# A change to a kernel

A Trainium2 kernel in raw Bass. Each change is traced through the code before it is run; then its result is given, and at the end why.

## The inputs

From the reference program:

~~~python
D_MODEL = 1024
BATCH = 1
SEQ = 512
DEPTH = 2
GRID_W = 64
CTX_LEN = 256
EPS = 1e-6
F_MIN = 1e-6
A_HEAD_DIM = 128
A_HEADS = D_MODEL // (2 * A_HEAD_DIM)
A_WIDTH = A_HEADS * A_HEAD_DIM
HGRN_CHUNK = 64
B_GROUPS = 4
B_WIDTH = D_MODEL - A_WIDTH
B_GROUP_DIM = B_WIDTH // B_GROUPS
B_CHUNK = 128
EV_IN = 5 * A_WIDTH + 2 * B_WIDTH
C_WIDTH = D_MODEL // 4
C_GROUPS = 4
C_GROUP_DIM = C_WIDTH // C_GROUPS
MLA_V_DIM = 128
MLA_HEADS = (D_MODEL - C_WIDTH) // MLA_V_DIM
MLA_NOPE = 128
MLA_ROPE = 64
MLA_QK = MLA_NOPE + MLA_ROPE
Q_LORA = 384
KV_LORA = 256
OD_IN = C_WIDTH + Q_LORA + KV_LORA + MLA_ROPE
ROPE_THETA = 10000.0
ATTN_BLOCK = 128
D_FF = 2816
CONV_W = 3
DEPTH_2 = 1
DN_HEADS = 8
DN_DK = 128
DN_DV = 128
DN_QK_WIDTH = DN_HEADS * DN_DK
DN_WIDTH = DN_HEADS * DN_DV
CONV_K = 4
CHUNK = 64
DIL_CONFIGS = ((128, 1), (512, 4), (2048, 16))
HEADS_PER_GROUP = 4
ATTN_HEADS = HEADS_PER_GROUP * len(DIL_CONFIGS)
ATTN_HEAD_DIM = 64
N_IN = sum(IN_SPLITS)
def setup_inputs(seed=0):
    out = dict(first_inputs(seed))
    for name, value in second_inputs(seed + 1).items():
        if name != "x":
            out[name + "_2"] = value
    return out
def setup_inputs(seed=0):
    import zlib
    import numpy as np
    out = dict(_drawn_inputs(seed))
    spreads = {}
    factors = {'ctx': 6.292,
     'norm_mix_w': 7.522,
     'norm_ffn_w': 6.319,
     'ev_onorm_w': 8.0,
     'ev_vnorm_w': 8.0,
     'ev_bs': 3.466,
     'od_qa_norm_w': 8.0,
     'od_w_qb': 2.769,
     'od_kva_norm_w': 8.0,
     'od_q_norm_w': 8.0,
     'od_k_norm_w': 8.0,
     'ffn_conv_b': 8.0,
     'norm_w_2': 7.359,
     'ada_b_2': 8.0,
     'a_log_2': 2.986,
     'dn_norm_w_2': 8.0,
     'final_norm_w_2': 2.781}
    for name, (base, spread) in spreads.items():
        noise = np.random.default_rng([zlib.crc32(name.encode()), seed]).standard_normal(out[name].shape)
        drawn = base * np.exp(spread * noise) if base else spread * noise
        out[name] = jnp.asarray(drawn.astype(out[name].dtype))
    for name, factor in factors.items():
        out[name] = (out[name] * factor).astype(out[name].dtype)
    return out
~~~

## The kernel

This version passes the check below. Parts that the changes do not touch are left out, as marked.

~~~python
import concourse.bass as bass
from concourse import mybir
from contextlib import ExitStack
import itertools
F32 = mybir.dt.float32
F32R = mybir.dt.float32r
ALU = mybir.AluOpType
ACT = mybir.ActivationFunctionType
AX = mybir.AxisListType
P = 128
D = 1024
DT = D // P
CTX = 256
LAT = 512
# ... lines 15 to 36 left out
        self.rstd = self.keep("rstd", [P, TOK])
    def keep(self, name, shape, dt=F32):
# ... lines 39 to 42 left out
        for _ in range(n):
# ... lines 44 to 55 left out
def even(n, a, b):
    return [a + (k + 0.5) * (b - a) / n for k in range(n)]
def merged(*times):
    turns = [(at, t) for t, own in enumerate(times) for at in own]
    return [t for _, t in sorted(turns)]
def weave(order, *programs):
    for t in order:
        next(programs[t], None)
    for program_ in programs:
        for _ in program_:
            pass
class Side:
    def __init__(self, K, c, name, w_t, w_first, first, n, rows, scratch, bias, mod, buffers=None):
# ... lines 69 to 77 left out
        self.loaded = [loaded0, loaded1]
# ... lines 79 to 105 left out
    def __init__(self, K, name, hi, lo, x, segs, scales, waits):
        self.K, self.hi, self.lo, self.x, self.segs, self.scales, self.waits = K, hi, lo, x, segs, scales, waits
        self.first = [self.PAIR + a - segs[0][0] for a, b, scale, shift in segs]
        self.pair_at = [0] + ([self.PAIR + TOK] if len(segs) > 1 else [])
        self.one_more, self.ready, self.shift_hi, self.hi_done, self.lo_done = K.signals(
            name, "one_more scale_ready shift_hi hi_done lo_done")
# ... lines 112 to 115 left out
        pair, last, half = self.PAIR, self.first[-1], T // 2
# ... lines 117 to 124 left out
        order = [seg[3] for seg in self.segs] if len(self.segs) > 1 else [self.segs[0][3]] * 2
# ... lines 126 to 128 left out
        for wait in self.waits:
# ... lines 130 to 163 left out
    def __init__(self, K, c, name, w, n, kt, rhs_hi, rhs_lo, t0, T, on_act, on_dve, nxt, extra="", side=None,
                 rms_of=None, acc=None, after=None, split_turn=1, parts=1, then=1, ready=None, scaled=None,
                 makes=None, square=None, rms_ps=None, low_on_pool=False, low_turns=None, first_split=False):
        nc = K.nc
        self.K, self.name, self.w, self.n, self.kt, self.T, self.t0 = K, name, w, n, kt, T, t0
        self.nxt, self.side, self.rms_of, self.after, self.parts = nxt, side, rms_of, after, parts
# ... lines 170 to 172 left out
        self.given_acc, self.scaled, self.makes, self.low_on_pool = acc, scaled, makes, low_on_pool
# ... lines 174 to 182 left out
        self.mm_done, self.free, self.more = names[0], names[1:a + 1], names[a + 1:]
# ... lines 184 to 194 left out
        self.slots = (n + 1) * kt
# ... lines 196 to 198 left out
        self.then = then if nxt is not None else 0
        K.split_ahead = self.then
        K.tiles += n
    def out(self, i):
        out = self.acc[i % len(self.acc)]
        if self.scaled is None:
            return out
        return out[:, 0:self.T] if self.scaled.pair_last(self.T) else out[:, Scaled.PAIR:]
    def shift(self, i):
        at = self.T if self.scaled.pair_last(self.T) else 0
        return self.acc[i % len(self.acc)][:, at:at + Scaled.PAIR]
    def freed(self, i):
        return self.free[i % len(self.acc)], i // len(self.acc) + 1
    def took(self, last, i):
        last.then_inc(self.freed(i)[0], 1)
# ... lines 214 to 241 left out
        K, n = self.K, self.n
# ... lines 243 to 248 left out
        for _ in range(self.slots):
            yield
    def act(self, act):
        K, nc = self.K, self.K.nc
# ... lines 253 to 289 left out
        K, nc = self.K, self.K.nc
# ... lines 291 to 302 left out
        K, nc = self.K, self.K.nc
# ... lines 304 to 343 left out
        K, nc = self.K, self.K.nc
# ... lines 345 to 405 left out
def product(K, name, w, n, kt, rhs_hi, rhs_lo, t0, T, on_act, on_dve, nxt, extra="", side=None, rms_of=None,
            busy=0):
# ... lines 408 to 430 left out
def copy_out(K, dst, func, others=()):
    def take(act, f, i):
        act.wait_ge(f.mm_done, i + 1)
        f.took(K.nc.scalar.activation(dst[:, i, :], f.out(i), others[i] if i in others else func), i)
    return [(0, take)]
# ... lines 436 to 444 left out
def model_norm(K, name, x, t0, T, mods, hi=None, lo=None, plain=None, work=None,
               rows=None, given=True):
    nc = K.nc
    Q = 2
    pieces = [(s, s + Q) for s in range(0, DT, Q)]
# ... lines 450 to 452 left out
        rstd = K.rstd[:, t0:t0 + T]
        ps = c.enter_context(nc.psum_tensor(f"{name}_ps", [P, 1024], F32))
        squared, total, logged, rooted, scaled, hi_done, rows_in = K.signals(
            name, "squared total logged rooted scaled hi_done rows_in")
# ... lines 457 to 523 left out
        last = g.K.nc.scalar.activation(dst[:, a:b], dst[:, a:b], ACT.Identity, bias=g.K.shift[:, i % 2, v:v + 1])
    last.then_inc(signal, 1)
def times_roots(g, dve, dst, i):
    K, nc = g.K, g.K.nc
# ... lines 528 to 533 left out
    def take(dve, g, i):
        if i >= 2:
            dve.wait_ge(g.more[0], i - 1)
        times_roots(g, dve, dst[:, i, :], i)
# ... lines 538 to 541 left out
    def __init__(self, K, name, hi, lo, work, x, a, b, scale, shift, roots, plan):
        self.K, self.hi, self.lo, self.work, self.x, self.a, self.b = K, hi, lo, work, x, a, b
        self.scale, self.shift, self.roots, self.plan = scale, shift, roots, plan
        self.rooted_out, self.hi_out, self.lo_out = K.signals(name, "rooted_out hi_out lo_out")
# ... lines 546 to 569 left out
        self.K, self.T, self.conv_w, self.conv_b = K, T, conv_w, conv_b
# ... lines 571 to 573 left out
        self.flows = []
# ... lines 575 to 701 left out
    def __init__(self, nc, name):
        self.nc, self.name, self.base = nc, name, nc.sbuf_base
    def at(self, n, offset, shape, dt=F32):
# ... lines 705 to 712 left out
    def __init__(self, K, c, lb_cols):
        self.nc, self.lb_cols = K.nc, lb_cols
        self.lb = c.enter_context(K.nc.sbuf_tensor("gf_lb", [P, 5, 2 * A_HEADS], F32))
        self.up, self.e_done, self.p_inv, self.p_done, self.lb_done, self.ready = K.signals(
            "gf", "logits_up e_done p_inv p_done lb_done one_minus")
    def act(self, act):
        act.wait_ge(self.up, 1)
        self.nc.scalar.activation(self.lb[:, 1, :], self.lb[:, 0, :], ACT.Exp).then_inc(self.e_done, 1)
# ... lines 721 to 737 left out
        self.K, self.A, self.x, self.cols, self.mod, self.scale = K, A, x, cols, mod, scale
        self.c, self.bias, self.norm_w = col("c"), col("ada_b0"), col("norm_mix0")
        self.h_hi, self.h_lo, self.raw, self.square, self.weights, self.rows = h_hi, h_lo, raw, square, weights, rows
# ... lines 741 to 750 left out
        K.split_ahead = 2
    def sp(self, sp):
        K, A = self.K, self.A
        def ada(g, pieces=range(4)):
# ... lines 755 to 771 left out
        K, nc, x = self.K, self.nc, self.x
# ... lines 773 to 799 left out
        rstd = K.rstd[:, :]
# ... lines 801 to 803 left out
        nc.scalar.activation(rstd, self.rms_ps, ACT.Ln, bias=K.eps[:, 0:1], scale=1.0 / D).then_inc(self.logged, 1)
        act.wait_ge(self.logged, 1)
        nc.scalar.activation(rstd, rstd, ACT.Exp, scale=-0.5).then_inc(self.rooted, 1)
# ... lines 807 to 816 left out
        K, nc, x, mod = self.K, self.nc, self.x, self.mod
# ... lines 818 to 867 left out
        K, nc = self.K, self.nc
# ... lines 869 to 916 left out
        acc = [c.enter_context(nc.psum_tensor(f"qvz_acc{j}", [P, 1024], F32)) for j in range(2)]
# ... lines 918 to 922 left out
        scaled, floored, turned, v_back = K.signals("pj", "scaled floored turned v_back")
        def take(act, f, i):
            act.wait_ge(f.mm_done, i + 1)
            dst, func = ((q, ACT.Silu), (v, ACT.Copy), (z, ACT.Sigmoid), (z, ACT.Sigmoid))[i // H]
            f.took(nc.scalar.activation(dst[:, i - H * min(i // H, 2), :], f.out(i), func), i)
            if i == 0:
                bounds.act(act)
# ... lines 930 to 968 left out
        order = merged(even(flow.slots, 0, flow.slots),
                       even(2 * n_chunks, (2 * H + 1) * DT, (4 * H - 1) * DT))
# ... lines 971 to 996 left out
        self.K, self.q, self.v, self.z, self.masks_in = K, q, v, z, masks_in
# ... lines 998 to 1003 left out
        self.masks = masks
        U32 = mybir.dt.uint32
        self.mask = [[masks[:, d, l * LATE:(l + 1) * LATE].bitcast(U32) for l in range(NL)]
                     + [masks[:, d, NL * LATE:NL * LATE + CHUNK].bitcast(U32)] for d in range(2)]
        self.rel = [taken(f"rel{d}", NL + 3, work) for d in range(2)]
        self.k, self.S, self.state = ([taken(f"{n}{d}", 1, work)[:, 0, :] for d in range(2)]
                                      for n in ("k", "S", "state"))
        self.kt = taken("kt", 1, work)[:, 0, :]
        self.eb_end = [c.enter_context(nc.sbuf_tensor(f"gl_eb_end{d}", [P, H], F32)) for d in range(2)]
        bank = [c.enter_context(nc.psum_tensor(f"gl_bank{m}", [P, 512], F32)) for m in range(4)]
        self.ps_s, self.ps_u, self.ps_o = bank[0:2], bank[2], bank[3]
# ... lines 1015 to 1052 left out
    def sp(self, sp):
        sp.dma_start(self.masks, self.masks_in).then_inc(self.loaded, 16)
# ... lines 1055 to 1187 left out
        def take(n):
            if self.earlier(n) is not None:
                return
            act.wait_ge(self.o_done, n + 1)
            nc.scalar.activation(self.of_z(n), self.heads(self.ps_o[:, :]), ACT.Copy).then_inc(self.o_taken, 1)
# ... lines 1193 to 1197 left out
        def value(n, h):
            return self.v[:, h, self.at(n)]
# ... lines 1200 to 1256 left out
    TURNS = 12
    def __init__(self, K, c, ws_in, bs_in, weights, out, work, taken):
        nc = self.nc = K.nc
        self.K, self.out, self.weights, self.ws_in, self.bs_in = K, out, weights, ws_in, bs_in
# ... lines 1261 to 1281 left out
        for part in range(2):
# ... lines 1283 to 1291 left out
        at, _, width = f.banks[part]
# ... lines 1293 to 1298 left out
        for part in range(2):
# ... lines 1300 to 1303 left out
    def sp(self, sp):
        sp.dma_start(self.ws, self.ws_in).then_inc(self.loaded, 16)
        sp.dma_start(self.bs, self.bs_in).then_inc(self.loaded, 16)
    def act(self, act, f):
        nc, K, H = self.nc, self.K, self.HALF
# ... lines 1309 to 1336 left out
        nc, K, H = self.nc, self.K, self.HALF
# ... lines 1338 to 1395 left out
        at = {"x": 0, "rest": 0}
# ... lines 1397 to 1401 left out
        masks = K.rstd[:, :].rearrange("p (d t) -> p d t", d=2)
        gl = Recurrence(K, c, q, v, z, masks, A["gla_masks"].rearrange("p (d t) -> p d t", d=2), None, taken)
        cm = ChunkMix(K, c, A["ws_t"], A["bs"], weights, y_mlp, None, taken)
        acc = [c.enter_context(nc.psum_tensor(f"uv_acc{j}", [P, 512], F32)) for j in range(3)]
# ... lines 1406 to 1426 left out
        order = merged(flow_times, even(flow_g.slots, flow.n * tile, (flow.n + flow_g.n + 1) * tile),
                       gl.times(0, 8, 14.3), mix_times)
# ... lines 1429 to 1450 left out
    def __init__(self, K, c, o, weights, y_mlp, x, x_in, x_back, sq, roots, hi, lo):
        nc = self.nc = K.nc
        self.K, self.o, self.weights, self.y_mlp, self.x, self.x_in, self.x_back = K, o, weights, y_mlp, x, x_in, x_back
        self.sq, self.roots, self.hi, self.lo = sq, roots, hi, lo
        self.ps = None
        (self.squared, self.total, self.logged, self.rooted, self.normed, self.gated, self.hi_done,
         self.mlp_hi, self.o_split, self.mlp_split, self.front) = K.signals(
             "gr", "squared total logged rooted normed gated hi_done mlp_hi o_split mlp_split front")
# ... lines 1459 to 1465 left out
    def sp(self, sp):
        sp.dma_start(self.x[:, 0:4, :], self.x_in[:, 0:4, :]).then_inc(self.front, 16)
# ... lines 1468 to 1676 left out
    def __init__(self, widths):
        self.at, self.width = {}, 0
        for name, width in widths:
            self.at[name] = (self.width, width)
            self.width += width
# ... lines 1682 to 1738 left out
    def __init__(self, K, name, parts_after=1):
        self.K, self.nc, self.name, self.parts_after = K, K.nc, name, parts_after
        (self.squared, self.total, self.logged, self.rooted, self.normed, self.hi_done, self.split) = K.signals(
            name, "squared total logged rooted normed hi_done split")
# ... lines 1743 to 1747 left out
    def width(self, j):
        return self.jobs[j][0][0].shape[1]
# ... lines 1750 to 1835 left out
    def sp(self, sp):
        sp.dma_start(self.fc[:, :], self.dft_c).then_inc(self.loaded, 16)
        sp.dma_start(self.ft, self.dft_t).then_inc(self.loaded, 16)
# ... lines 1839 to 1877 left out
    def dve(self, dve):
        for _ in range(3 * self.NT):
            yield
        for f in range(2):
            dve.wait_ge(self.hi_done, f + 1)
            self.nc.vector.tensor_tensor(self.lo[:, f, :], self.ps_y[:, :], self.hi[:, f, :].bitcast(F32),
                                         ALU.subtract).then_inc(self.lo_done, 1)
            for _ in range(self.NT if f == 0 else 2):
                yield
class Rotate:
    TURNS = 3
    def __init__(self, K, c, jobs, table, swap):
        nc = self.nc = K.nc
        self.jobs, self.table, self.swap = jobs, table, swap
        self.tab = c.enter_context(nc.sbuf_tensor("ro_tab", [P, 2, LAT], F32))
        self.sw = c.enter_context(nc.sbuf_tensor("ro_sw", [P, P], F32))
        self.other = c.enter_context(nc.sbuf_tensor("ro_other", [P, LAT], F32))
        self.ps = c.enter_context(nc.psum_tensor("ro_ps", [P, 512], F32))
        self.loaded, self.swapped, self.by_sin, self.by_cos, self.done = K.signals(
            "ro", "loaded swapped by_sin by_cos done")
    def sp(self, sp):
        sp.dma_start(self.tab[:, :, :], self.table).then_inc(self.loaded, 16)
        sp.dma_start(self.sw[:, :], self.swap).then_inc(self.loaded, 16)
# ... lines 1901 to 1937 left out
    def take(self, act, i, p):
        m = i * self.parts + p
        act.wait_ge(self.mm_done, m + 1)
        if m == 0:
            act.wait_ge(*self.dst_free)
        self.took(self.K.nc.scalar.activation(self.dst(p, i), self.out(m)[:, 0:self.width], ACT.Copy), m)
# ... lines 1944 to 1972 left out
        def sb(n, shape):
            return c.enter_context(nc.sbuf_tensor("la_" + n, shape, F32))
# ... lines 1975 to 2079 left out
def layer1(K, nc, A, x, col, mods, scale2, od, y_hi, y_lo):
    with ExitStack() as odd:
        def sb(n, shape, dt=F32, where=odd):
            return where.enter_context(nc.sbuf_tensor("od_s_" + n, shape, dt))
# ... lines 2084 to 2093 left out
        with ExitStack() as c:
# ... lines 2095 to 2126 left out
            times = even(3, 0.1, 0.7 * step) + even(3, 0.7 * step, 1.6 * step)
# ... lines 2128 to 2177 left out
def late(K, nc, A, x, col, mods, scale2, mod2, y_hi, y_lo):
# ... lines 2179 to 2184 left out
    h_hi, h_lo = (E.at(f"h_{part}", h_at + m * DT * W * 4, [P, DT, W], F32R) for m, part in enumerate(("hi", "lo")))
# ... lines 2186 to 2190 left out
    with ExitStack() as c:
        acc = [c.enter_context(nc.psum_tensor(f"late_acc{j}", [P, 1024], F32)) for j in range(2)]
        rms_ps = c.enter_context(nc.psum_tensor("late_rms_ps", [P, 1024], F32))
# ... lines 2194 to 2207 left out
        at, times = 0.0, []
        flows = [oo] + ff.flows
# ... lines 2210 to 2265 left out
DN_HEADS = 8
NG = 2
GH = DN_HEADS // NG
DN_SCALE = float(P) ** -0.5
class NormPieces:
    def __init__(self, K, name, x, scale, norm_w, mod_scale, shift, work, hi, lo):
        self.K, self.nc, self.x, self.scale, self.norm_w, self.mod_scale = K, K.nc, x, scale, norm_w, mod_scale
        self.shift, self.work, self.hi, self.lo = shift, work, hi, lo
        self.ready, self.scaled, self.hi_done, self.lo_done = K.signals(name, "ready scaled hi_done lo_done")
    def waits(self):
        return [[(self.lo_done, k + 1)] for k in range(DT)]
    def act(self, act):
        for k in range(DT):
            act.wait_ge(self.scaled, k + 1)
            self.nc.scalar.activation(self.hi[:, k, :], self.work[:, k, :], ACT.Identity,
                                      bias=self.shift[:, k:k + 1]).then_inc(self.hi_done, 1)
# ... lines 2282 to 2298 left out
class Projections:
    HEADS = 24
    def __init__(self, K, c, w, h_hi, h_lo, ab, dst, z_first, taps_w, a_log, dt_bias, by_token, nxt, ready):
# ... lines 2302 to 2304 left out
        def sb(n, shape):
            return c.enter_context(nc.sbuf_tensor("dq_" + n, shape, F32))
# ... lines 2307 to 2309 left out
        acc = [c.enter_context(nc.psum_tensor(f"dq_acc{j}", [P, LAT], F32)) for j in range(2)]
# ... lines 2311 to 2323 left out
    Q = 4
    def take(self, act, f, i):
# ... lines 2326 to 2508 left out
BLOCK = 32
JOINS = (64, 128)
def delta_rule(K, qkv, by_token, spare, cst, joins, make_flow):
    nc = K.nc
    H, W, NB = DN_HEADS, GH * P, P // BLOCK
    TURNS = LAT // CHUNK
    HALVES = TURNS * NG
    with ExitStack() as c:
        def sb(n, shape):
            return c.enter_context(nc.sbuf_tensor("dr_" + n, shape, F32))
        upto, after, upto_scaled = cst[:, 0, :], cst[:, 1, :], cst[:, 2, :]
# ... lines 2520 to 2522 left out
        low, attn, part, X, XT, kend, state = (
# ... lines 2524 to 2537 left out
        flow = make_flow(c, [c.enter_context(nc.psum_tensor("dr_acc", [P, LAT], F32))[:, :], bank[1][0]])
# ... lines 2539 to 2575 left out
        def gather(eng, e, b, signal):
            heads = slice(e * HEADS // 2, (e + 1) * HEADS // 2)
            eng.dma_start(b_in[b * HEADS + heads.start:b * HEADS + heads.stop], out_blocks[heads, b]).then_inc(signal, 16)
        def in_order(own_pieces):
# ... lines 2580 to 2582 left out
            def begin(m):
# ... lines 2584 to 2698 left out
        slots = (even(with_low, 3.0, made_low) + even(with_begin, made_low, begun)
# ... lines 2700 to 2703 left out
        with K.block() as block:
# ... lines 2705 to 2717 left out
            def _(act):
# ... lines 2719 to 2727 left out
                def send(e):
                    half = HALVES * GH // 2
# ... lines 2730 to 2790 left out
                def out(G, s):
                    act.wait_ge(o_full[G], s + 1)
                    nc.scalar.activation(src(0, G, s), v3(bank[G][2]), ACT.Copy).then_inc(o_out[G], 1)
# ... lines 2794 to 2798 left out
            def _(dve):
# ... lines 2800 to 2823 left out
                def solve(G, s, j):
# ... lines 2825 to 2830 left out
                    shape = [P, j + 1, BLOCK - 1 - j]
# ... lines 2832 to 2855 left out
                def keys(G, s):
# ... lines 2857 to 2921 left out
            def _(pe):
# ... lines 2923 to 2977 left out
                def keys_turn(G, s):
# ... lines 2979 to 2982 left out
                    else:
                        pe.wait_ge(low_exp[1], TURNS)
# ... lines 2985 to 2991 left out
                def product5(G, s):
                    pe.wait_ge(part_in[G], 2 * s + 1)
                    pe.wait_ge(x_in[G], s + 1)
                    if s or G:
                        pe.wait_ge(kend_in[1 - G], earlier(G, s))
                        if s == 0:
                            pe.wait_ge(*flow.freed(flow.n - 2))
                    else:
                        pe.wait_ge(low_exp[0], TURNS)
                    each_head(bank[G][0], lambda h: part[:, G, hc(h)], lambda h: X[:, G, hc(h)], p5_full[G])
                def change5(G, s):
# ... lines 3003 to 3009 left out
                    else:
                        pe.wait_ge(lowt_out[G], TURNS)
                        pe.wait_ge(low_made[G], TURNS)
# ... lines 3013 to 3058 left out
                weave(order, in_order({"key_products": key_products, "low_decays": low_decays, "low_turn": low_turn,
                                       "values_turn": values_turn, "attn_decays": attn_decays,
                                       "grow_decays": grow_decays, "keys_turn": keys_turn, "queries": queries,
                                       "product5": product5, "change5": change5, "product6": product6,
                                       "change6": change6, "old_state": old_state, "new_values": new_values,
# ... lines 3064 to 3133 stand in the diff
                yield
            for r in range(2):
                act.wait_ge(self.exp_done, 2 * u + r + 1)
                nc.scalar.activation(self.lcol[:, r, :], self.den[:, r, :], ACT.Ln).then_inc(self.logged, 1)
# ... lines 3138 to 3177 stand in the diff
            for r in range(2):
                dve.wait_ge(self.logged, 2 * u + r + 1)
                nc.vector.tensor_tensor(self.lcol[:, r, :], self.lcol[:, r, :], self.nmin[:, r, :],
                                        ALU.subtract).then_inc(self.lsum, 1)
            yield
# ... lines 3183 to 3205 stand in the diff
            for b in range(NB):
                first = b if g else max(b - 1, 0)
                spans = [(b * WB, b * P)] if g else [(b * WB, first * P), (b * WB + P, b * P)]
# ... lines 3209 to 3225 stand in the diff
            pe.wait_ge(self.vt_in, u + 1)
            pe.wait_ge(self.pt_in, 2 * u + 1)
            yield
            pe.wait_ge(self.pt_in, 2 * u + 2)
            for b in range(NB):
                both = g == 0 and b > 0
# ... lines 3232 to 3242 stand in the diff
            for b in range(NB):
                for r in range(2):
                    last = nc.tensor.matmul(self.ps_l[64 * r:64 * r + 64, b * P:(b + 1) * P], self.lrow[:, r, b, :],
                                            ident, start=True, stop=True)
# ... lines 3247 to 3271 stand in the diff
        self.z, self.hi, self.lo, self.top, self.tot, self.slots = z, hi, lo, top, tot, 7
        (self.m1, self.m2, self.less, self.e_done, self.t1, self.t2, self.log_done, self.inv, self.gated,
         self.weighed, self.normed, self.silu_done, self.hi_out, self.lo_done) = K.signals(
            "wg", "m1 m2 less e_done t1 t2 log_done inv gated weighed normed silu_done hi_out lo_done")
        self.g3 = [lse[:, 2 * g:2 * g + 2, :] for g in range(3)]
        self.o3 = [out[:, 2 * g:2 * g + 2, :] for g in range(3)]
    def of(self, t, g):
        return t[:, 2 * g:2 * g + 2, :]
    def dve(self, dve):
# ... lines 3281 to 3286 left out
        for g in range(3):
            nc.vector.tensor_tensor(g3[g], g3[g], top, ALU.subtract).then_inc(self.less, 1)
# ... lines 3289 to 3307 left out
        for g in range(3):
            dve.wait_ge(self.hi_out, g + 1)
            nc.vector.tensor_tensor(self.of(self.lo, g), o3[g], self.of(self.hi, g).bitcast(F32),
                                    ALU.subtract).then_inc(self.lo_done, 1)
# ... lines 3312 to 3334 left out
class NormedReadout:
    Q = 4
    TIMES = (0.3, 1.2, 2.1, 3.0, 4.0, 4.9, 5.8, 6.7, 8.5, 9.5, 10.5, 12.5, 14, 15.5, 17, 18.5, 19.5, 24, 25, 27, 28.5,
             30, 31.5, 33, 34.5)
    def __init__(self, K, c, o, z, weights, hi, lo):
        nc, Q = K.nc, self.Q
        self.nc, self.K, self.o, self.z, self.weights, self.hi, self.lo = nc, K, o, z, weights, hi, lo
        self.sq = c.enter_context(nc.sbuf_tensor("no_sq", [P, 2, LAT], F32))
        self.roots = c.enter_context(nc.sbuf_tensor("no_roots", [P, Q, LAT], F32))
        self.ps = c.enter_context(nc.psum_tensor("no_ps", [P, 6 * LAT], F32))
        (self.squared, self.total, self.logged, self.rooted, self.normed, self.gated, self.hi_out, self.lo_done,
         self.silu_done) = K.signals("no", "squared total logged rooted normed gated hi_out lo_done silu_done")
# ... lines 3347 to 3423 left out
class LastProduct(Flow):
# ... lines 3425 to 3427 left out
    def __init__(self, K, c, name, w, n, hi, lo, x, gate, weight, y, y_waits, square, rms_ps, ready, acc, after):
# ... lines 3429 to 3516 left out
    def end_act(self, act):
        nc, i = self.K.nc, self.n - 1
        for h in range(2):
            rstd = self.K.rstd[:, self.of(h, CTX)]
# ... lines 3521 to 3529 left out
            nc.scalar.activation(rstd, rstd, ACT.Exp, scale=-0.5).then_inc(self.rooted, 1)
    def end_dve(self, dve):
        nc, i = self.K.nc, self.n - 1
        for h in range(2):
            dve.wait_ge(self.half_done, h + 1)
            nc.vector.scalar_tensor_tensor(
                out=self.x[:, i, self.of(h, CTX)], in0=self.half_acc[h], scalar=self.gate[:, i:i + 1],
                in1=self.x[:, i, self.of(h, CTX)], op0=ALU.mult, op1=ALU.add).then_inc(self.half_added, 1)
        dve.wait_ge(*self.y_waits)
        dve.wait_ge(self.half_added, 2)
        for h in range(2):
            dve.wait_ge(self.rooted, h + 1)
            for k in self.ON_DVE:
                nc.vector.scalar_tensor_tensor(
                    out=self.y[:, k, self.of(h)], in0=self.x[:, k, self.of(h, CTX)], scalar=self.weight[:, k:k + 1],
                    in1=self.K.rstd[:, self.of(h, CTX)], op0=ALU.mult, op1=ALU.mult).then_inc(self.scaled_dve, 1)
    def end_pool(self, pool):
        nc = self.K.nc
        pool.wait_ge(self.times_weight, len(self.ON_POOL))
        for h in range(2):
            pool.wait_ge(self.rooted, h + 1)
            for k in self.ON_POOL:
                nc.gpsimd.tensor_tensor(self.y[:, k, self.of(h)], self.y[:, k, self.of(h)],
                                        self.K.rstd[:, self.of(h, CTX)], ALU.mult).then_inc(self.scaled_pool, 1)
# ... lines 3554 to 3560 left out
def second(K, nc, A, out, x, col, mods, scale1):
    with ExitStack() as body:
        def sb(n, shape, dt=F32, where=body):
            return where.enter_context(nc.sbuf_tensor("s2_" + n, shape, dt))
        E = Arena(nc, "s2")
        qkv = sb("qkv", [P, 24, LAT])
        z = sb("z", [P, DT, LAT])
        o, ya = qkv[:, 0:DT, :], qkv[:, 0:DT, :]
        groups = [qkv[:, 8:14, :], qkv[:, 14:20, :], qkv[:, 8:14, :], qkv[:, 14:20, :]]
        ob, yb = z[:, 0:6, :], z[:, :, :]
        h_hi, h_lo = sb("h_hi", [P, DT, LAT], F32R), sb("h_lo", [P, DT, LAT], F32R)
        norm = NormPieces(K, "n2", x, scale1[:, 0, :], col("norm_2"), mods(1, 0), mods(0, 0), qkv[:, 0:DT, :], h_hi, h_lo)
        def flow_of_h(name, w, n, on_act, on_dve, nxt, extra=""):
            def make(c, acc):
                return Flow(K, c, name, w, n, DT, h_hi, h_lo, 0, LAT, on_act, on_dve, nxt, extra, acc=acc)
            return make
        with ExitStack() as dn:
            by_token = sb("by_token", [P, LAT // CHUNK, 2 * DN_HEADS], F32, dn)
            masks, joins = K.rstd[:, 0:3 * P].rearrange("p (m t) -> p m t", m=3), K.rstd[:, 3 * P:5 * P + P // BLOCK]
            with ExitStack() as pr:
                ab = sb("ab", [P, LAT], F32, pr)
                delta_projections(K, norm, A["dn_qkv"], h_hi, h_lo, ab[:, :], qkv, z[:, 0, :], col("conv_2"),
                                  col("a_log"), col("dt_bias"), by_token, (A["dn_z"], DT),
                                  ((masks, A["dr_consts"]), (joins, A["dr_joins"])))
            delta_rule(K, qkv, by_token, x, masks, joins,
                       flow_of_h("dz", A["dn_z"], DT - 1, copy_out(K, z[:, 1:, :], ACT.Copy), [], (A["da0"], DT)))
        with ExitStack() as rd:
            o_hi, o_lo = sb("o_hi", [P, DT, LAT], F32R, rd), sb("o_lo", [P, DT, LAT], F32R, rd)
            with ExitStack() as c:
                r = NormedReadout(K, c, o, z, col("dn_norm"), o_hi, o_lo)
                acc = [c.enter_context(nc.psum_tensor(f"dp0_acc{j}", [P, LAT], F32)) for j in range(2)]
                f1 = Flow(K, c, "dp0", A["da0"], 6, DT, h_hi, h_lo, 0, LAT, copy_out(K, groups[0], ACT.Copy), [],
                          (A["proj_a"], DT), acc=acc, then=2)
                f2 = Flow(K, c, "pa", A["proj_a"], DT, DT, o_hi, o_lo, 0, LAT, copy_out(K, ya, ACT.Copy), [],
                          (A["da1"], DT), acc=acc, after=f1, ready=[[(r.lo_done, k + 1)] for k in range(DT)])
                step, begin2 = 6.9, 6 * 6.9
                order = merged(even(f1.slots, 0, 7 * step), even(f2.slots, begin2, begin2 + (DT + 1) * 5.75), r.TIMES)
                with K.block() as block:
# ... lines 3599 to 3607 left out
                        weave(order, f1.dve(dve), f2.dve(dve), r.dve(dve))
                    @block.tensor
                    def _(pe):
# ... lines 3611 to 3623 stand in the diff
            m_hi, m_lo = (E.at(f"m_{part}", m * DT * LAT * 4, [P, DT, LAT], F32R) for m, part in ((1, "hi"), (2, "lo")))
            prod, square = lse[:, 0:2, :], lse[:, 2:5, :]
            def sigmoid(act, g, i):
                act.wait_ge(g.mm_done, i + 1)
# ... lines 3628 to 3631 left out
                g.took(nc.scalar.activation(sig[:, i % 2, :], g.out(i), ACT.Sigmoid), i)
            def gate_a(dve, g, i):
                dve.wait_ge(*g.freed(i))
# ... lines 3635 to 3639 left out
            def gate_b(dve, g, i):
                used, summed_up, in_upper, in_lower = g.more
                dve.wait_ge(*g.freed(i))
# ... lines 3643 to 3649 left out
            def lower(dve, g, i):
                used, summed_up, in_upper, in_lower = g.more
                dve.wait_ge(in_upper, i + 1)
                nc.vector.tensor_tensor(m_lo[:, i, :], ya[:, i, :], m_hi[:, i, :].bitcast(F32),
                                        ALU.subtract).then_inc(in_lower, 1)
            with ExitStack() as c:
                w = Weighed(K, ob, lse, zb, b_hi, b_lo, qkv[:, 20:22, :], qkv[:, 22:24, :])
                acc = [c.enter_context(nc.psum_tensor(f"tail_acc{j}", [P, LAT], F32)) for j in range(2)]
                rms_ps = c.enter_context(nc.psum_tensor("tail_rms_ps", [P, 1024], F32))
                g1 = Flow(K, c, "pga", A["gate_a"], DT, DT, h_hi, h_lo, 0, LAT, [(0, sigmoid)], [(0, gate_a)],
# ... lines 3660 to 3663 left out
                g3 = Flow(K, c, "pgb", A["gate_b"], DT, DT, h_hi, h_lo, 0, LAT, [(0, sigmoid), (2, upper)],
                          [(0, gate_b), (2, lower)], (A["w_out2"], DT), "used summed_up in_upper in_lower", acc=acc,
                          after=g2, then=2)
                g4 = LastProduct(K, c, "po", A["w_out2"], DT, m_hi, m_lo, x, mods(2, 0), col("final"), ya,
                                 (g3.more[3], DT), square, rms_ps, [[(g3.more[3], k + 1)] for k in range(DT)], acc, g3)
                flows, begin, times = [g1, g2, g3, g4], 0.0, []
# ... lines 3670 to 3699 left out
def layout2(np, I, A, blocks):
# ... lines 3701 to 3729 left out
    A["da_mask12"] = np.stack([np.tile(own, 4), np.tile(cls, 4)]).astype(np.float32)
def layout0(np, A):
    qg, vz = A["ev_qg"], A["ev_vz"]
    half = A_HEADS * P
# ... lines 3734 to 3739 left out
    s_, t_ = t[:, None], t[None, :]
    masks = []
# ... lines 3742 to 3757 left out
def _layout(np, I):
# ... lines 3759 to 3785 left out
    s_, t_ = t[:, None], t[None, :]
    masks = np.zeros((2, P, len(LEVELS) + 1, CHUNK), np.float32)
# ... lines 3788 to 3833 left out
~~~

## The check

Each version is built for the chip and then run in the instruction-level simulator with its race detector on. The run must end, and the outputs must be finite and agree with the reference within bounds. A version can fail by a data race, a semaphore race, a deadlock, NaN or inf, wrong values, a read of memory that it has not written, or a refusal by the build. The simulator fills memory that was never written with NaN and refuses most reads of bytes that still belong to an earlier tile.

## Change 1, to the kernel above

~~~diff
--- before.py
+++ after.py
@@ -3064,70 +3064,88 @@
                                        "read_out": read_out, "update": update}), flow.pe(pe))
 class Dilated:
     TURNS = 10
-    def __init__(self, K, c, g, qkv, mask, out, lse):
+    def __init__(self, K, c, qkv, masks, out, lse, spare):
         nc = self.nc = K.nc
-        self.K, self.g, self.qkv, self.mask, self.o, self.lse = K, g, qkv, mask, out, lse
+        self.K, self.qkv, self.masks, self.o, self.lse = K, qkv, masks, out, lse
         self.NB = NB = LAT // P
-        self.WB = 2 * P if g == 0 else P
-        self.WS = WS = NB * self.WB
-        self.slots = 2 * self.TURNS
+        self.n = 2 * len(qkv)
+        self.slots = self.n * self.TURNS
+        widths = [self.width(g) for g in range(len(qkv))]
         def sb(n, shape):
-            return c.enter_context(nc.sbuf_tensor(f"da{g}_{n}", shape, F32))
-        self.msk = sb("msk", [P, WS])
-        self.qs, self.ks, self.vs, self.vt = (sb(n, [P, LAT]) for n in ("qs", "ks", "vs", "vt"))
-        self.p, self.pt = sb("p", [P, 2, WS]), sb("pt", [P, 2, WS])
+            return c.enter_context(nc.sbuf_tensor(f"da_{n}", shape, F32))
+        msk = sb("msk", [P, widths[0] + widths[2]])
+        self.msk = [msk[:, 0:widths[0]], K.rstd[:, 0:widths[1]], msk[:, widths[0]:]]
+        self.qs, self.ks, self.vs = (sb(n, [P, 2, LAT]) for n in ("qs", "ks", "vs"))
+        self.vt = spare[:, 2:4, :]
+        self.p, self.pt = sb("p", [P, 2, max(widths)]), sb("pt", [P, 2, max(widths)])
         self.nmin, self.den, self.inv, self.lcol = (sb(n, [P, 2, NB]) for n in ("nmin", "den", "inv", "lcol"))
-        self.lrow = sb("lrow", [P, 2, NB, 64])
-        self.ps_s = [c.enter_context(nc.psum_tensor(f"da{g}_ps_s{r}", [P, WS], F32)) for r in range(2)]
-        self.ps_v = self.ps_l = c.enter_context(nc.psum_tensor(f"da{g}_ps_v", [P, 512], F32))
-        self.ps_o = c.enter_context(nc.psum_tensor(f"da{g}_ps_o", [P, 512], F32))
+        self.lrow = spare[:, 0:2, :].rearrange("p r (b c) -> p r b c", c=64)
+        self.ps_s = [c.enter_context(nc.psum_tensor(f"da_ps_s{r}", [P, max(widths)], F32)) for r in range(2)]
+        self.ps_v = self.ps_l = c.enter_context(nc.psum_tensor("da_ps_v", [P, 512], F32))
+        self.ps_o = c.enter_context(nc.psum_tensor("da_ps_o", [P, 512], F32))
         (self.loaded, self.qk_in, self.v_in, self.v_turned, self.vt_in, self.scored, self.scaled, self.least,
          self.exp_done, self.inverted, self.normed, self.logged, self.lsum, self.rows,
          self.p_turned, self.pt_in, self.o_done, self.l_done, self.taken_l, self.turn_done) = K.signals(
-            f"da{g}", "loaded qk_in v_in v_turned vt_in scored scaled least exp_done inverted normed logged "
+            "da", "loaded qk_in v_in v_turned vt_in scored scaled least exp_done inverted normed logged "
             "lsum rows p_turned pt_in o_done l_done taken_l turn_done")
-    def order(self, t):
-        if self.g == 0:
+        self.made_by = {}
+    def value(self, at):
+        return self.vt[:, at // CTX, at % CTX:at % CTX + 64]
+    def block_width(self, g):
+        return 2 * P if g == 0 else P
+    def width(self, g):
+        return self.NB * self.block_width(g)
+    def order(self, g, t):
+        if g == 0:
             return t
-        if self.g == 1:
+        if g == 1:
             return t.rearrange("p (i b) -> p b i", b=4)
         return t.rearrange("p (i b r) -> p b i r", b=4, r=4)
-    def blocked(self, t):
-        if self.g == 0:
+    def blocked(self, g, t):
+        if g == 0:
             return t
-        if self.g == 1:
+        if g == 1:
             return t.rearrange("p (b i) -> p b i", b=4)
         return t.rearrange("p (b i r) -> p b i r", b=4, r=4)
-    def pieces(self, dst_order, dst, src_order, src_):
-        if self.g < 2:
-            return [(dst_order(dst), src_order(src_))]
-        d, s_ = dst_order(dst), src_order(src_)
+    def pieces(self, g, dst_order, dst, src_order, src_):
+        d, s_ = dst_order(g, dst), src_order(g, src_)
+        if g < 2:
+            return [(d, s_)]
         return [(d[:, b], s_[:, b]) for b in range(4)]
     def v4(self, t):
         return t.rearrange("p (b k) -> p b k", b=self.NB)
     def sp(self, sp):
-        sp.dma_start(self.msk[:, :], self.mask).then_inc(self.loaded, 16)
+        for msk, source in zip(self.msk, self.masks):
+            sp.dma_start(msk, source).then_inc(self.loaded, 16)
         for _ in range(self.slots):
             yield
     def act(self, act):
         nc, NB = self.nc, self.NB
-        for u in range(2):
-            if u > 0:
-                act.wait_ge(self.turn_done, u)
-            for dst, part in ((self.qs, 0), (self.ks, 1), (self.vs, 2)):
-                for d, s_ in self.pieces(self.blocked, dst[:, :], self.order, self.qkv[:, 2 * part + u, :]):
+        def gather(u):
+            g, v, j = u // 2, u % 2, u % 2
+            if g in self.made_by:
+                act.wait_ge(*self.made_by[g].freed(4 + v))
+            if u >= 2:
+                act.wait_ge(self.turn_done, u - 1)
+            for dst, part, done in ((self.vs, 2, self.v_in), (self.qs, 0, None), (self.ks, 1, self.qk_in)):
+                for d, s_ in self.pieces(g, self.blocked, dst[:, j, :], self.order, self.qkv[g][:, 2 * part + v, :]):
                     last = nc.scalar.activation(d, s_, ACT.Copy)
-                if part:
-                    last.then_inc((None, self.qk_in, self.v_in)[part], 1)
+                if done is not None:
+                    last.then_inc(done, 1)
+        gather(0)
+        for u in range(self.n):
+            g, v = u // 2, u % 2
+            WB, WS = self.block_width(g), self.width(g)
             yield
             act.wait_ge(self.v_turned, u + 1)
-            nc.scalar.activation(self.vt[:, :], self.ps_v[:, :], ACT.Copy).then_inc(self.vt_in, 1)
+            nc.scalar.activation(self.vt, self.ps_v[:, :].rearrange("p (m c) -> p m c", m=2),
+                                 ACT.Copy).then_inc(self.vt_in, 1)
             yield
             yield
             for r in range(2):
                 act.wait_ge(self.least, 2 * u + r + 1)
                 for b in range(NB):
-                    keys = slice(b * self.WB, (b + 1) * self.WB)
+                    keys = slice(b * WB, (b + 1) * WB)
                     last = nc.scalar.activation(self.p[:, r, keys], self.p[:, r, keys], ACT.Exp, scale=-1.0,
                                                 bias=self.nmin[:, r, b:b + 1], accum_out=self.den[:, r, b:b + 1])
                 last.then_inc(self.exp_done, 1)
@@ -3138,40 +3156,46 @@
             yield
             for r in range(2):
                 act.wait_ge(self.p_turned, 2 * u + r + 1)
-                nc.scalar.activation(self.pt[:, r, :], self.ps_s[r][:, :], ACT.Copy).then_inc(self.pt_in, 1)
+                nc.scalar.activation(self.pt[:, r, 0:WS], self.ps_s[r][:, 0:WS], ACT.Copy).then_inc(self.pt_in, 1)
                 act.wait_ge(self.lsum, 2 * u + r + 1)
                 nc.scalar.activation(self.lrow[:, r, :, :], self.lcol[:, r, :].unsqueeze(2).to_broadcast([P, NB, 64]),
                                      ACT.Copy).then_inc(self.rows, 1)
                 yield
+            if u + 1 < self.n:
+                gather(u + 1)
             yield
             act.wait_ge(self.l_done, u + 1)
-            for d, s_ in self.pieces(self.order, self.lse[:, u, :], self.blocked, self.ps_l[:, :]):
+            for d, s_ in self.pieces(g, self.order, self.lse[g][:, v, :], self.blocked, self.ps_l[:, :]):
                 last = nc.scalar.activation(d, s_, ACT.Copy)
             last.then_inc(self.taken_l, 1)
             yield
     def dve(self, dve):
-        nc, NB, WB, SC = self.nc, self.NB, self.WB, 64.0 ** -0.5
+        nc, NB, SC = self.nc, self.NB, 64.0 ** -0.5
         p, v4 = self.p, self.v4
-        dve.wait_ge(self.loaded, 16)
-        for u in range(2):
+        dve.wait_ge(self.loaded, 16 * len(self.masks))
+        for u in range(self.n):
+            g, v = u // 2, u % 2
+            WB, WS = self.block_width(g), self.width(g)
             yield
             yield
             for r in range(2):
                 n = 2 * u + r
                 dve.wait_ge(self.scored, n + 1)
-                nc.vector.scalar_tensor_tensor(out=p[:, r, :], in0=self.ps_s[r][:, :], scalar=-SC, in1=self.msk[:, :],
-                                               op0=ALU.mult, op1=ALU.subtract).then_inc(self.scaled, 1)
+                if u:
+                    dve.wait_ge(self.p_turned, n - 1)
+                nc.vector.scalar_tensor_tensor(out=p[:, r, 0:WS], in0=self.ps_s[r][:, 0:WS], scalar=-SC,
+                                               in1=self.msk[g], op0=ALU.mult, op1=ALU.subtract).then_inc(self.scaled, 1)
                 dve.wait_ge(self.scaled, n + 1)
                 if u:
                     dve.wait_ge(self.exp_done, n - 1)
-                nc.vector.tensor_reduce(self.nmin[:, r, :], v4(p[:, r, :]), AX.X, ALU.min).then_inc(self.least, 1)
+                nc.vector.tensor_reduce(self.nmin[:, r, :], v4(p[:, r, 0:WS]), AX.X, ALU.min).then_inc(self.least, 1)
                 yield
             for r in range(2):
                 n = 2 * u + r
                 dve.wait_ge(self.exp_done, n + 1)
                 nc.vector.reciprocal(self.inv[:, r, :], self.den[:, r, :]).then_inc(self.inverted, 1)
                 dve.wait_ge(self.inverted, n + 1)
-                nc.vector.tensor_tensor(v4(p[:, r, :]), v4(p[:, r, :]),
+                nc.vector.tensor_tensor(v4(p[:, r, 0:WS]), v4(p[:, r, 0:WS]),
                                         self.inv[:, r, :].unsqueeze(2).to_broadcast([P, NB, WB]),
                                         ALU.mult).then_inc(self.normed, 1)
                 yield
@@ -3183,23 +3207,25 @@
             yield
             yield
             dve.wait_ge(self.o_done, u + 1)
-            for d, s_ in self.pieces(self.order, self.o[:, u, :], self.blocked, self.ps_o[:, :]):
+            for d, s_ in self.pieces(g, self.order, self.o[g][:, v, :], self.blocked, self.ps_o[:, :]):
                 last = nc.vector.tensor_copy(d, s_)
-            dve.wait_ge(self.taken_l, u + 1)
             last.then_inc(self.turn_done, 1)
             yield
     def pe(self, pe):
-        nc, K, g, NB, WB = self.nc, self.K, self.g, self.NB, self.WB
+        nc, K, NB = self.nc, self.K, self.NB
         ident = K.ident[:, :]
         def block_of(t, b):
             return t[:, b * P:(b + 1) * P]
-        for u in range(2):
+        for u in range(self.n):
+            g, j = u // 2, u % 2
+            WB, WS = self.block_width(g), self.width(g)
             if u > 0:
                 pe.wait_ge(self.turn_done, u)
+                pe.wait_ge(self.taken_l, u)
             yield
             pe.wait_ge(self.v_in, u + 1)
             for b in range(NB):
-                last = nc.tensor.transpose(block_of(self.ps_v, b), block_of(self.vs, b), ident)
+                last = nc.tensor.transpose(block_of(self.ps_v, b), block_of(self.vs[:, j, :], b), ident)
             last.then_inc(self.v_turned, 1)
             yield
             pe.wait_ge(self.qk_in, u + 1)
@@ -3209,17 +3235,17 @@
                 for col, key in spans:
                     for r in range(2):
                         half = slice(64 * r, 64 * r + 64)
-                        last = nc.tensor.matmul(self.ps_s[r][:, col:col + P], self.qs[half, b * P:(b + 1) * P],
-                                                self.ks[half, key:key + P], start=True, stop=True)
+                        last = nc.tensor.matmul(self.ps_s[r][:, col:col + P], self.qs[half, j, b * P:(b + 1) * P],
+                                                self.ks[half, j, key:key + P], start=True, stop=True)
             last.then_inc(self.scored, 2)
             yield
             yield
             yield
             for r in range(2):
-                if u == 0 and r == 0:
+                if j == 0 and r == 0:
                     K.keep_busy(self.ps_o[:, 0:P], (12, 9, 4)[g])
                 pe.wait_ge(self.normed, 2 * u + r + 1)
-                for b in range(self.WS // P):
+                for b in range(WS // P):
                     last = nc.tensor.transpose(block_of(self.ps_s[r], b), self.p[:, r, b * P:(b + 1) * P], ident)
                 last.then_inc(self.p_turned, 1)
                 yield
@@ -3232,11 +3258,11 @@
                 if both:
                     for r in range(2):
                         at = (b - 1) * P + 64 * r
-                        nc.tensor.matmul(self.ps_o[64 * r:64 * r + 64, b * P:(b + 1) * P], self.vt[:, at:at + 64],
+                        nc.tensor.matmul(self.ps_o[64 * r:64 * r + 64, b * P:(b + 1) * P], self.value(at),
                                          self.pt[:, r, b * WB:b * WB + P], start=True, stop=False)
                 for r in range(2):
                     at = b * P + 64 * r
-                    last = nc.tensor.matmul(self.ps_o[64 * r:64 * r + 64, b * P:(b + 1) * P], self.vt[:, at:at + 64],
+                    last = nc.tensor.matmul(self.ps_o[64 * r:64 * r + 64, b * P:(b + 1) * P], self.value(at),
                                             self.pt[:, r, (b + 1) * WB - P:(b + 1) * WB], start=not both, stop=True)
             last.then_inc(self.o_done, 1)
             pe.wait_ge(self.rows, 2 * u + 2)
@@ -3247,25 +3273,46 @@
             last.then_inc(self.l_done, 1)
             yield
             yield
-def dilated_attention(K, g, qkv, mask, out, lse, make_flow):
+def dilated_attention(K, qkv, masks, out, lse, spare, weights, h_hi, h_lo, nxt):
     nc = K.nc
     with ExitStack() as c:
-        d = Dilated(K, c, g, qkv, mask, out, lse)
-        f = make_flow(c, [c.enter_context(nc.psum_tensor(f"da{g}_acc{j}", [P, LAT], F32)) for j in range(2)])
-        order = merged(even(d.slots, 0, f.slots - 4), even(f.slots, 0, f.slots))
+        d = Dilated(K, c, qkv[0:3], masks, out, lse, spare)
+        acc = [c.enter_context(nc.psum_tensor(f"da_acc{j}", [P, LAT], F32)) for j in range(2)]
+        flows = []
+        for g, (name, w) in enumerate(weights):
+            def take(act, f, i, g=g):
+                if i == 0 and g:
+                    act.wait_ge(d.v_in, 2 * g)
+                    act.wait_ge(d.qk_in, 2 * g)
+                act.wait_ge(f.mm_done, i + 1)
+                f.took(nc.scalar.activation(qkv[g + 1][:, i, :], f.out(i), ACT.Copy), i)
+            last = g + 1 == len(weights)
+            flows.append(Flow(K, c, name, w, 6, DT, h_hi, h_lo, 0, LAT, [(0, take)], [],
+                              nxt if last else (weights[g + 1][1], DT), acc=acc, after=flows[-1] if flows else None,
+                              then=1 if last else 2))
+            if not last:
+                d.made_by[g + 1] = flows[-1]
+        turns, times = [], []
+        for g, f in enumerate(flows):
+            begin = g * 6 * DT
+            turns += even(2 * d.TURNS, begin, begin + f.slots - 4 if g + 1 == len(flows) else begin + 6 * DT)
+            times.append(even(f.slots, begin, begin + f.slots))
+        order = merged(turns, *times)
         with K.block() as block:
             @block.sync
             def _(sp):
-                weave([], d.sp(sp), f.sp(sp))
+                weave([], d.sp(sp))
+                for f in flows:
+                    weave([], f.sp(sp))
             @block.scalar
             def _(act):
-                weave(order, d.act(act), f.act(act))
+                weave(order, d.act(act), *[f.act(act) for f in flows])
             @block.vector
             def _(dve):
-                weave(order, d.dve(dve), f.dve(dve))
+                weave(order, d.dve(dve), *[f.dve(dve) for f in flows])
             @block.tensor
             def _(pe):
-                weave(order, d.pe(pe), f.pe(pe))
+                weave(order, d.pe(pe), *[f.pe(pe) for f in flows])
 class Weighed:
     def __init__(self, K, out, lse, z, hi, lo, top, tot):
         self.nc, self.K = K.nc, K
@@ -3611,13 +3658,11 @@
                         weave(order, f1.pe(pe), f2.pe(pe), r.pe(pe))
         with ExitStack() as at:
             lse = sb("lse", [P, 6, LAT], F32, at)
-            then = [("dp1", A["da1"], (A["da2"], DT)), ("dp2", A["da2"], (A["da_z"], DT)),
-                    ("dbz", A["da_z"], (A["gate_a"], DT))]
-            for g in range(3):
-                name, w, nxt = then[g]
-                dilated_attention(K, g, groups[g], A["da_mask0"] if g == 0 else A["da_mask12"][g - 1],
-                                  ob[:, 2 * g:2 * g + 2, :], lse[:, 2 * g:2 * g + 2, :],
-                                  flow_of_h(name, w, 6, copy_out(K, groups[g + 1], ACT.Copy), [], nxt))
+            dilated_attention(K, groups, [A["da_mask0"], A["da_mask12"][0], A["da_mask12"][1]],
+                              [ob[:, 2 * g:2 * g + 2, :] for g in range(3)],
+                              [lse[:, 2 * g:2 * g + 2, :] for g in range(3)], x[:, :, 0:CTX],
+                              [("dp1", A["da1"]), ("dp2", A["da2"]), ("dbz", A["da_z"])], h_hi, h_lo,
+                              (A["gate_a"], DT))
             zb = groups[3]
             b_hi, b_lo = sb("b_hi", [P, 6, LAT], F32R, at), sb("b_lo", [P, 6, LAT], F32R, at)
             sig = sb("sig", [P, 2, LAT], F32, at)
~~~

### Trace

1. The hunks in order:
- `Dilated.__init__`: one object for three groups, n = 6 turns. `qs`, `ks`, `vs` gain two slots. `vt` and `lrow` move into `spare`, and mask 1 into `K.rstd`. `ps_s` is sized by max(widths).
- Helpers (`order`, `blocked`, `pieces`) take g; `value` and `made_by` are new.
- `sp`: three mask DMAs on `loaded`.
- `act`: `gather(u)` is hoisted one turn early, with a wait on a flow's `freed`.
- `dve`: `loaded` becomes 48, a `p_turned` wait is added, and `taken_l` is dropped before `turn_done`.
- `pe`: `taken_l` is added; slot j, `value(at)` and `j == 0` are used.
- `dilated_attention`: one block with three chained flows. The caller passes `x[:, :, 0:CTX]`.

2. PSUM. widths = 4·256, 4·128, 4·128 = 1024, 512, 512. Each `ps_s` is 4 KiB, two banks, so four in all. `ps_v`, `ps_o` and two `da_acc` add four, which makes 8 of 8. No further PSUM tensor is printed for these flows. This equals the old group 0 demand, so it fits.

3. SBUF. Old group 0: msk 4, qs/ks/vs/vt 8, p 8, pt 8, lrow 2, about 30 KiB. New: msk 6, qs/ks/vs 12, p 8, pt 8, about 34 KiB. With `lse` 12 that is 46 KiB over the body, against 44 KiB for the readout (32 + 4 + 8). The named tensors are x 24, qkv 48, z 16, h 32, which make 120, and 166 with these. The weight buffers are in left-out lines, so the total cannot be formed; growth is small.

4. Shapes in borrowed space. `spare` is [P, 8, 256]. `lrow` = rows 0:2 split as (b c), c = 64, gives b = 4 = NB. `vt` = rows 2:4, [P, 2, 256], and the ACT source `ps_v` rearranged m=2 matches. `value(at)`: at = 448 gives row 1, columns 192:256; at = 192 gives row 0, 192:256; no run crosses a row. Both areas are written by ACT before PE reads (`vt_in`, `rows`). The columns of x used later are `self.of(h, CTX)`, past 256. `K.rstd[:, 0:512]` held delta-rule masks up to column 644, but that was an earlier block; its next printed use is in `LastProduct`. No overlap in time is found.

5. Masks: three DMAs of 16 each, and the wait `16 * len(self.masks)` = 48. The Trainium skill's DMA page says only the full count means all data landed; 48 is full for all three, so no partial count can pass. Source widths 1024, 512, 512 fit (`np.tile(.., 4)`).

6. Does gathering early overwrite a slot in use? `gather(u+1)` in turn u waits `turn_done` ≥ u, so turn u-1, the last user of that slot, has finished: its `o_done` follows its transposes and scores on PE, and the skill has matmuls complete in program order. `gather(1)` has no such wait but writes the fresh slot 1. `gather(2)` waits 1, `gather(5)` waits 4. `qk_in` rides on the `ks` copy, after `qs` in ACT's strict FIFO.

7. Does removing `taken_l` from DVE leave `ps_l` open? Turn u+1's transposes into `ps_v` would overwrite it, but PE now has `pe.wait_ge(self.taken_l, u)`. `lrow` is rewritten in turn u+1 only after ACT waited `l_done` u+1 in turn u. `lse` is used in a later block.

8. Buffer `p`: DVE's write for n = 2u+r waits `p_turned` ≥ n-1. For u=1, r=0 that is 1, turn 0's r=0; for u=5, r=1 it is 10, turn 4's r=1. `nmin` is guarded by `exp_done` n-1. `ps_s`: PE had waited `pt_in` 2u+2 before rewriting. `vt` is rewritten after `v_turned`, which follows the old `o_done` on PE. These accesses are ordered.

9. Group data. `gather(2)` reads tiles 0, 2, 4 of flow 0 and waits `freed(4)` = (free[0], 3); all three even tiles have counted. `gather(3)` waits `freed(5)` = (free[1], 3), covering 1, 3, 5. Group 2 (qkv 8:14) overwrites group 0: flow 1's take(0) waits `v_in` and `qk_in` ≥ 2, after gathers 0 and 1. Flow 2 overwrites group 1 and waits 4, after gathers 2 and 3. Read-after-write and write-after-read both hold.

10. Deadlock question: these waits are on ACT for ACT's own increments, so emission order decides. ACT yields per turn: 1, then 2 and 3, exp 4 and 5, log 6, `pt` 7 and 8, then gather, 9, 10; total 10 = TURNS. So `gather(u+1)` is emitted on the ninth step. `gather(2)` is step index 18 at 48/20 = 2.4 each: 44.4. Flow 0 has 56 slots at unit pitch; tile 4 is multiplied in slots 32–39, and `(0, take)` points to slot 40, time 40.5. `gather(3)`: 48 + 8.5·2.4 = 68.4 against take(5) at 48.5. `gather(4)`: 92.4 against 88.5. `gather(5)`: 96 + 8.5·2.6 = 118.1, long after. In the other direction, `gather(1)` at 20.4 precedes flow 1's take(0) at 56.5, and `gather(3)` at 68.4 precedes 104.5. `Flow.act` is left out, so the exact take slot is not visible; the margin is 3.9 slots.

11. Cross-engine steps: PE yields 10 a turn, DVE 10. `turn_done` and `taken_l` are both at index 9, and PE waits for them at index 0 of the next turn. The `o_done` matmuls are at PE index 8, after `rows` at ACT index 7. The gather at ACT index 8 waits only on the previous turn and on earlier takes. No cycle appears.

12. Flow chaining: `after=`, a shared `acc` and `then=2` match the f1/f2 pair already in the readout. Weights follow da0, proj_a, da1, da2, da_z, gate_a, and each `nxt` names the right one. `sp` loads flow by flow. `weave` indexes programs 0 to 3, and `merged(turns, *times)` produces 0 to 3. The closure binds `g=g`, and `qkv[g + 1]` reaches groups[3] = `zb`.

13. Weighing: no fault is met in the printed lines. The riskiest new access is `gather(2)` reading a group made by a flow in the same block. `act.wait_ge(*self.made_by[g].freed(4 + v))` closes its data side, and the order 40.5 before 44.4 its deadlock side. Residual doubt lies with the left-out take slot and the SBUF total. The forecast is a pass.

Verdict before the run: it passes the check (chance of passing: 80 in 100).

### Result

The version passed the check. It also gave the right result on a Trainium2 chip.

## Why change 1 passed

A near version failed with a data race:

~~~text
PsumBankConflict: PSUM bank conflict (core 0): PE WRITE(da_ps_v) and the earlier Activation READ(da_ps_v) both use PSUM bank 4, partitions 0-31, and nothing orders them: the earlier instruction is Activation instruction #1105 and engine PE is only synchronized with Activation instructions through #1102.
Prior Instruction I-20242 : ACT Activation wait:S[da_l_done]>=1 out=[dt.float32@s2_lse_set:[[3072, 128], [1, 512]]] in=[dt.float32@da_ps_v_set:[[512, 128], [1, 512]], 0, 1, 0] func=ActivationFunctionType.Copy  update:S[da_taken_l]++1
[cut]
~~~

From that version to this one:

~~~diff
--- before.py
+++ after.py
@@ -3210,5 +3210,4 @@
             for d, s_ in self.pieces(g, self.order, self.o[g][:, v, :], self.blocked, self.ps_o[:, :]):
                 last = nc.vector.tensor_copy(d, s_)
-            dve.wait_ge(self.taken_l, u + 1)
             last.then_inc(self.turn_done, 1)
             yield
@@ -3223,4 +3222,5 @@
             if u > 0:
                 pe.wait_ge(self.turn_done, u)
+                pe.wait_ge(self.taken_l, u)
             yield
             pe.wait_ge(self.v_in, u + 1)
~~~

The easiest place to break was `ps_v`, which is also `ps_l`. `gather(u + 1)` now stands ahead of the ACT copies of `self.ps_l` into `lse`. PE's `pe.wait_ge(self.v_in, u + 1)` therefore no longer covers those reads. In the kernel before the change, the gather for the next turn followed them on ACT's FIFO, so `v_in` did the ordering there.

The near version relied on `dve.wait_ge(self.taken_l, u + 1)` placed between `last = nc.vector.tensor_copy(d, s_)` and `last.then_inc(self.turn_done, 1)`. The increment belongs to the copy issued before the wait, so a turn's `turn_done` says nothing about the same turn's `taken_l`. That rule follows from the code and agrees with the skill's PSUM page, where engine-attached updates fire on the instruction's completion.

The message fits: the ACT read that updates `da_taken_l`, instruction #1105, and PE's write of `da_ps_v` share bank 4, while PE is synchronized with ACT only through #1102. The transpose of the next turn is the likely writer.

This version puts `pe.wait_ge(self.taken_l, u)` on PE beside the `turn_done` wait, before `v_in` and the transposes, which orders the write after the read.

The trace in hindsight. The forecast was right. Step 7 decided it: it asked whether `ps_l` was left open and closed that with `pe.wait_ge(self.taken_l, u)`. It did not say that the removed DVE wait never held back the same turn's `turn_done`, nor that hoisting the gather took away the cover of `v_in`; step 13 then named `gather(2)` as the riskiest access instead.

Recounted: 34 KiB, `freed(4)` at count 3, 44.4 against 40.5, and ten yields a turn on ACT, DVE and PE.

Step 10 assumed the slot of `(0, take)`, since `Flow.act` is left out, and step 3 could not total SBUF. The pass settles that the emission order does not deadlock and that the build finds space; the chip run gave the right result.

To carry over. When a gather is moved ahead of a PSUM read on the same engine, recheck which signal ordered that bank's next TensorE write. A wait placed after an instruction does not delay the increment attached to that instruction.
